# A change to a kernel

A Trainium2 kernel in raw Bass. Each change is traced through the code before it is run; then its result is given, and at the end why.

## The inputs

From the reference program:

~~~python
D_MODEL = 2048
BATCH = 1
SEQ = 256
DEPTH = 1
HEAD_DIM = 64
N_MIXERS = 4
HEADS_PER_MIXER = 8
GROUP_WIDTH = HEADS_PER_MIXER * HEAD_DIM
MIX_WIDTH = N_MIXERS * GROUP_WIDTH
N_HEADS_TOTAL = N_MIXERS * HEADS_PER_MIXER
SCALE = HEAD_DIM ** -0.5
REL_BUCKETS = 32
REL_MAX_DIST = 2048
DILATED_CONFIGS = ((128, 1), (512, 4), (2048, 16))
SWA_WINDOW = 128
SWA_KV_HEADS = 2
MOBA_BLOCK = 256
MOBA_TOPK = 3
NSA_KV_HEADS = 2
NSA_CMP_BLOCK = 32
NSA_CMP_STRIDE = 16
NSA_CMP_HIDDEN = 128
NSA_SLC_BLOCK = 64
NSA_SLC_TOPN = 16
NSA_WINDOW = 512
BAND_BLOCK = 128
QUERY_CHUNK = 64
N_EXPERTS = 16
N_EXPERT_GROUPS = 4
TOPK_GROUPS = 1
TOPK_EXPERTS = 2
D_EXPERT = 512
NORM_EPS = 1e-6
NEG_INF = -1e30
KV_B = SWA_KV_HEADS * HEAD_DIM
KV_D = NSA_KV_HEADS * HEAD_DIM
IN_COLS = sum(IN_SIZES)
D_HYENA = D_MODEL // 2
HYENA_GROUPS = 8
HYENA_ORDER = 2
HYENA_SHORT = 3
FILTER_EMB = 33
FILTER_ORDER = 64
FAST_DECAY = 0.3
SLOW_DECAY = 1.5
DECAY_TARGET = 1e-2
MOD_SHIFT = 0.0
N_DIR = 2
def setup_inputs(seed=0):
    out = dict(first_inputs(seed))
    for name, value in second_inputs(seed + 1).items():
        if name != "x":
            out[name + "_2"] = value
    return out
def setup_inputs(seed=0):
    import zlib
    import numpy as np
    out = dict(_drawn_inputs(seed))
    spreads = {}
    factors = {'norm1_g': 5.647, 'nsa_pe_k': 2.715, 'sinks': 8.0, 'mix_norm_g': 7.234, 'norm2_g': 4.425}
    for name, (base, spread) in spreads.items():
        noise = np.random.default_rng([zlib.crc32(name.encode()), seed]).standard_normal(out[name].shape)
        drawn = base * np.exp(spread * noise) if base else spread * noise
        out[name] = __import__('jax').numpy.asarray(drawn.astype(out[name].dtype))
    for name, factor in factors.items():
        out[name] = (out[name] * factor).astype(out[name].dtype)
    return out
~~~

## The kernel

This version passes the check below. Parts that the changes do not touch are left out, as marked.

~~~python
import math
from contextlib import ExitStack
import numpy as np
import concourse.bass as bass
from concourse import mybir
F32 = mybir.dt.float32
F32R = mybir.dt.float32r
ACT = mybir.ActivationFunctionType
ALU = mybir.AluOpType
AX = mybir.AxisListType.X
P = 128
T = 256
TH = T // P
D = 2048
DC = D // P
HD = 64
NH = 8
UNIT = 2048
HALF = UNIT // 2
ARENA = 14400
SLOTS = 4
# ... lines 22 to 26 left out
N_CMP = 15
# ... lines 28 to 31 left out
TWO_PI = (6.28125, 0.0019350051879882812, 3.0199159819e-07)
# ... lines 33 to 39 stand in the diff
]
NORMS = [("h1", 16), ("mixA", 4), ("mixC", 4), ("mixB", 4), ("mixD", 4), ("hm", 16), ("x1", 0), ("h2", 16), ("hf", 16), ("y", 0)]
def norm_count(name, kind, n):
    for other, tiles in NORMS:
        if other == name:
            return n
        n += {"sq": 2, "ms": 1, "rt": 1, "xh": 2 * (tiles > 0), "t": tiles // 2, "f": tiles // 4, "hi": tiles // 4,
              "lo": tiles // 4}[kind]
FFN_TILES = (16, 16, 12)
BASE, UNITS = {}, 0
# ... lines 50 to 63 left out
def shape_tables():
# ... lines 65 to 101 left out
    lo, hi = math.log(1e-2) / 1.5, math.log(1e-2) / 0.3
# ... lines 103 to 109 left out
        self.engine, self.sem, self.n, self.off = engine, sem, 0, 0
# ... lines 111 to 119 left out
def two_blocks(nc, d, out):
    with ExitStack() as ctx:
        def sb(name, shape, dt=F32):
            return ctx.enter_context(nc.sbuf_tensor(name, shape, dt))
        raw = sb("raw", [P, SLOTS, UNIT])
# ... lines 125 to 129 left out
        r_hi = sb("r_hi", [P, 16, T], F32R)
        r_lo = sb("r_lo", [P, 16, T], F32R)
        n_hi = sb("n_hi", [P, DC, 24], F32R)
        n_lo = sb("n_lo", [P, DC, 24], F32R)
        cols = sb("cols", [P, NCOLS])
        tab = sb("tab", [P, NTAB])
        ones = sb("ones", [P, P])
# ... lines 137 to 143 stand in the diff
        def at(off, *shape, parts=P):
            assert off + int(np.prod(shape)) <= ARENA
            v = arena[0:parts, off:off + int(np.prod(shape))]
            if len(shape) == 2:
                v = v.rearrange("p (a b) -> p a b", a=shape[0])
            if len(shape) == 3:
                v = v.rearrange("p (a b c) -> p a b c", a=shape[0], b=shape[1])
            return v
        ident = tab[:, TAB_ID:TAB_ID + P]
        flip = tab[:, TAB_FLIP:TAB_FLIP + P]
# ... lines 154 to 159 stand in the diff
        brow = nc.dram_tensor("bias_rows", (32, 384), F32, kind="Internal").ap()
        kf_dram = nc.dram_tensor("filters", (4, P, 5 * 512), F32, kind="Internal").ap()
        sems = {}
        def sem(name):
            if name not in sems:
                sems[name] = ctx.enter_context(nc.semaphore(name))
            return sems[name]
        landed = [sem(f"landed{s}") for s in range(SLOTS)]
        ada_done, hi_ready, lo_ready, half_done = sem("ada_done"), sem("hi_ready"), sem("lo_ready"), sem("half_done")
        mod_ready = sem("mod_ready")
# ... lines 170 to 173 left out
        qT, kT, v_a = at(0, 8, T, parts=64), at(2048, 8, T, parts=64), at(4096, TH, 512)
        smk, smv = at(2048, 5, 2, T), at(4608, 3, 2, P)
        toep = at(5376, 8, T)
        mix = at(7424, TH, 512)
        prob, pT = at(9216, 2, 384), at(9984, 2, 384)
        blocks = at(10752, 2, 16 * 30)
        hidc, kc, vc = at(11712, 2, 30), at(11772, 2, N_CMP, parts=64), at(11808, 2, HD, parts=N_CMP)
        cs, cp = at(11936, 8, 2, 16), at(12192, 8, 2, 16)
        cpT = at(12448, 512)
        mixf = at(12960, 4, T)
        mix_junk = at(12960, TH, 512)
        w1v, w2c, peT = at(5376, 16, P), at(13984, 2, HD), at(14112, 2, 32, parts=64)
        w1k = at(0, 16, P)
        xhat, hf = at(0, TH, D), at(4096, DC, T)
        row = at(8192, D)
        diag = at(10240, 2, P)
        acc = at(0, TH, D)
# ... lines 191 to 208 left out
        def group_base(phase):
            return BASE[phase] // SLOTS
        def run_groups(engine, phase, body, per_iter=1, before=None, after=None):
# ... lines 212 to 230 left out
        def _(sp):
            first = 0
            for s in range(SLOTS):
                sp.dma_start(raw[:, s, :], d["stream"][s]).then_inc(landed[s], 16)
            sp_units = d["stream"]
            with sp.Fori(1, ADA_UNITS // SLOTS) as g:
                for s in range(SLOTS):
                    sp.wait_ge(ada_done, 4 * g + s - 3)
                    sp.dma_start(raw[:, s, :], sp_units[bass.ds(4 * g + s, 1)].rearrange("a p n -> (a p) n"))\
                        .then_inc(landed[s], 16)
            for s in range(SLOTS):
                sp.wait_ge(ada_done, ADA_UNITS - 3 + s)
                sp.dma_start(raw[:, s, :], sp_units[ADA_UNITS + s]).then_inc(landed[s], 16)
            with sp.Fori(1, UNITS // SLOTS) as g:
                for s in range(SLOTS):
                    sp.wait_ge(lo_ready, 8 * g + 2 * s - 6)
# ... lines 247 to 257 stand in the diff
        @block.gpsimd
        def _(pool):
            def load(name, *pairs):
                for dst, src in pairs:
                    pool.dma_start(dst, src).then_inc(sem(name), 16)
# ... lines 263 to 270 left out
            x_rows = d["x"].rearrange("(h p) n -> p h n", p=P)
# ... lines 272 to 274 left out
            with pool.Fori(0, 4) as b:
# ... lines 276 to 278 left out
                pool.wait_ge(sem("spectrum_out"), 5 * b + 5)
                pool.dma_start(kf_dram[bass.ds(b, 1)].rearrange("a p n -> (a p) n"), at(F_KO, 2560))\
                    .then_inc(sem("kf_stored"), 16)
                pool.wait_ge(sem("kf_stored"), 16 * b + 16)
# ... lines 283 to 304 stand in the diff
            pool.wait_ge(sem("x_moe"), 2)
            load("ld_rowg", (row, d["final_g"].partition_broadcast(P)))
            pool.wait_ge(sem("seq_t"), 12)
            load("ld_dftz", (at(2560, 2048), d["dft_z"]))
# ... lines 309 to 318 left out
        def _(act):
            def hi(g, k):
                s, static = (k // 2) % SLOTS, isinstance(g, int)
                if k % 2 == 0:
                    act.wait_ge(landed[s], 16 * (ADA_UNITS // SLOTS + 1) + 16 * (g + k // 8))
                if not (static and 8 * g + k < 4):
                    act.wait_ge(half_done, 8 * g + (k - 3))
                act.activation(w_hi[:, k % 4, :], raw[:, s, (k % 2) * HALF:(k % 2 + 1) * HALF], ACT.Copy)\
                    .then_inc(hi_ready, 1)
# ... lines 328 to 331 left out
            def phase(name, step=None, per_iter=1):
                def body(g, i, final):
                    for k in range(8 * per_iter):
                        if not (final and k + 3 >= 8 * per_iter):
                            hi(g, k + 3)
                        if step:
                            step(g, i, k)
                run_groups(act, name, body, per_iter)
            def done(g, k):
                act.wait_ge(half_done, 8 * g + (k + 1))
            def copy(dst, src):
                return act.activation(dst, src, ACT.Copy)
# ... lines 344 to 348 left out
            with act.Fori(0, 4) as b:
                for n in range(4):
# ... lines 351 to 380 stand in the diff
                    if k == 7:
                        done(g, k)
# ... lines 383 to 389 stand in the diff
                        act.wait_ge(sem("att_max"), a + 1)
                        if a >= 2:
                            act.wait_ge(sem("att_t"), a - 1)
                        if sink:
                            act.activation(stat[:, 128 + 2 * (t % 4):130 + 2 * (t % 4)], stat[:, 8 + 2 * (t % 2):10 + 2 * (t % 2)],
                                           ACT.Exp, bias=stat[:, 32 + t:33 + t]).then_inc(sem("sink_exp"), 1)
                        for h, (lo, w) in enumerate(((0, 128), (128, 256))):
                            act.activation(prob[:, t % 2, lo:lo + w], ps[:, t % 2, lo:lo + w], ACT.Exp,
                                           scale=SCALE, bias=stat[:, 8 + 2 * (t % 2) + h:9 + 2 * (t % 2) + h],
                                           accum_out=stat[:, 120 + 2 * (t % 4) + h:121 + 2 * (t % 4) + h]).then_inc(sem("att_p"), 1)
                    if t >= 1:
                        a = first + t - 1
                        act.wait_ge(sem("att_t"), a + 1)
# ... lines 403 to 418 stand in the diff
                u = k // 2
                done(g, k)
                if u < 5:
                    copy(smk[0:64, u, 0, :], ps[0:64, u % 4, 0:T]).then_inc(sem("small_out"), 1)
                    copy(smk[0:64, u, 1, :], ps[64:128, u % 4, 0:T]).then_inc(sem("small_out"), 1)
                elif u == 7:
                    for h in range(TH):
# ... lines 426 to 431 stand in the diff
                act.wait_ge(sem("cmp_hidden"), n + 1)
                act.activation(hidc[:, n, :], ps[:, n, 0:30], ACT.Gelu_apprx_tanh).then_inc(sem("hid_act"), 1)
# ... lines 434 to 445 stand in the diff
                    act.wait_ge(sem("cmp_pv"), r)
                copy(cpT[0:N_CMP, :], ps[0:N_CMP, 6, :]).then_inc(sem("cmp_pt"), 1)
            exps(24, 16, False)
# ... lines 449 to 454 left out
            copy(n_hi[:, :, 0:16], at(ro, DC, 16)).then_inc(sem("router_hi"), 1)
            act.wait_ge(sem("logits"), 1)
            act.activation(at(ro + 272, TH, 16), ps[:, 6:8, 0:16], ACT.Sigmoid).then_inc(sem("affinity"), 1)
            def expert_step(g, i, k):
                u = k // 2
                if k == 0:
                    load_mod(late_slot, i + ADA_UNITS)
                if u >= 8 or k % 4 == 0 or k % 4 == 2:
                    return
                f = u // 2
                if k % 4 == 1:
                    done(g, k)
                    act.wait_ge(sem("moe_pair"), 4 * i + f + 1)
                    act.activation(g_act[:, f % 2, :], ps[:, u % 4, 0:T], ACT.Silu).then_inc(sem("moe_silu"), 1)
                else:
                    act.wait_ge(sem("moe_pair"), 4 * i + f + 3)
                    copy(r_hi[:, f, :], hid[:, f % 2, :]).then_inc(sem("moe_hi"), 1)
# ... lines 472 to 498 left out
            for h in range(8):
                act.wait_ge(sem("ysgu_f"), h + 1)
                copy(r_hi[:, 8 + h, :], yf[:, h % 2, :]).then_inc(sem("ysgu_hi"), 1)
            def sigmoid(dst, name):
                def step(g, i, k):
# ... lines 504 to 511 left out
            def merged_hi(g, i, k):
                act.wait_ge(sem("merged_f"), 8 * i + k + 5)
                copy(h_hi[:, bass.ds(8 * i + k, 1), :], mf[:, k % 2:k % 2 + 1, :]).then_inc(sem("merged_hi"), 1)
# ... lines 515 to 517 left out
            for part in range(3):
                def ffn_step(g, i, k, part=part):
# ... lines 520 to 525 left out
                    elif k % 4 == 3:
                        act.wait_ge(sem("ffn_pair"), 2 * i + (n0 + f + 3))
                        copy(r_hi[:, bass.ds(2 * i + f, 1), :], hid[:, f:f + 1, :]).then_inc(sem("ffn_hi"), 1)
                phase(f"ffn_in{part}", ffn_step)
                phase(f"ffn_down{part}")
            norm("y", ("cols_added", 2 + 20), spread=False)
# ... lines 532 to 547 stand in the diff
                            step(g, i, k)
                before = (lambda i: ch.enter(i, links)) if links else None
                run_groups(dve, name, body, per_iter, before, ch.leave if links else None)
            def done(g, k):
                dve.wait_ge(half_done, 8 * g + (k + 1))
# ... lines 553 to 555 left out
            def modulation(g):
                if not (isinstance(g, int) and g == 0):
                    dve.wait_ge(mod_ready, g)
# ... lines 559 to 563 left out
                dve.tensor_tensor(mod[:, bass.ds(4 * g, 4)], mod_sums, cols[:, bass.ds(4 * g + COLS["ada_b"], 4)], ALU.add)\
                    .then_inc(mod_ready, 1)
            def late_modulation(i):
                n = i + ADA_UNITS
                dve.wait_ge(mod_ready, i + ADA_UNITS // 4)
# ... lines 569 to 572 left out
                dve.tensor_tensor(mod[:, bass.ds(n, 1)], mod_sums[:, 0:1], cols[:, bass.ds(n + COLS["ada_b"], 1)], ALU.add)\
                    .then_inc(mod_ready, 1)
# ... lines 575 to 593 left out
            with dve.Fori(0, 4) as b:
# ... lines 595 to 613 left out
                for n in range(5):
                    dve.wait_ge(sem("spectrum_mm"), 5 * b + n + 1)
                    dve.tensor_tensor(at(F_KO + 512 * n, 512), ps[:, (0, 1, 2, 3, 5)[n], :], at(F_RN, 512), ALU.mult)\
                        .then_inc(sem("spectrum_out" if n in (2, 3) else "spectrum_cos"), 1)
                dve.wait_ge(sem("spectrum_cos"), 3 * b + 3)
                for n in (0, 1, 4):
                    o = at(F_KO + 512 * n, 512)
                    dve.tensor_tensor(o, o, at(F_HB, 512), ALU.add).then_inc(sem("spectrum_out"), 1)
                modulation(4 * b + 7)
# ... lines 623 to 628 stand in the diff
                ch(dve.reciprocal(stat[:, 6:8], stat[:, 4:6]))
                if not spread:
                    return
# ... lines 632 to 637 stand in the diff
                                      dst[0][:, first + c:first + c + 4, :].bitcast(F32), ALU.subtract)\
                        .then_inc(sem("norm_lo"), 1)
                for c in range(tiles):
                    if c % 2 == 0:
                        dve.wait_ge(sem("norm_t"), norm_count(name, "t", c // 2 + 1))
# ... lines 643 to 647 left out
                    if c % 4 == 3:
                        ins.then_inc(sem("norm_f"), 1)
                        dve.wait_ge(sem("norm_f"), norm_count(name, "f", c // 4 + 1))
# ... lines 651 to 657 left out
            norm("h1", gain=gain, bias=mod[:, 0:DC])
            dve.wait_ge(sem("narrow_hi"), 1)
            dve.tensor_tensor(n_lo[:, :, :], at(12960, DC, 24), n_hi[:, :, :].bitcast(F32), ALU.subtract)\
# ... lines 661 to 667 stand in the diff
                        b = t % 2
# ... lines 669 to 679 left out
                    if t >= 2:
# ... lines 681 to 683 left out
                        den = rden = stat[:, 120 + 2 * four:122 + 2 * four]
                        if sink:
                            dve.wait_ge(sem("sink_exp"), t - 1)
# ... lines 687 to 692 stand in the diff
                                      rden[:, half:half + 1], None, ALU.mult).then_inc(sem("att_out"), 1)
# ... lines 694 to 710 stand in the diff
                for par in range(2):
                    for part in range(2):
                        src = smk[0:64, 1 + n, :, 16 * part:16 * part + 240].rearrange("p g (n b) -> p b g n", b=16)
                        dst = blocks[64 * par:64 * par + 64, n, 240 * part:240 * part + 240]\
                            .rearrange("p (r g n) -> p r g n", r=8, g=2)
                        pe_v = peT[:, n, 16 * part:16 * part + 16].rearrange("p (r q) -> p q r", q=2)[:, par, :]
                        dve.tensor_tensor(dst, src[:, par:16:2, :, :],
                                          pe_v.unsqueeze(2).unsqueeze(3).broadcast_to([64, 8, 2, N_CMP]), ALU.add)\
# ... lines 719 to 728 stand in the diff
                         .broadcast_to([P, 8, 2, N_CMP]) for o in (TAB_CADD, TAB_C01))
            ch(dve.tensor_scalar(v15(cs), v15(ps[:, 7, 0:256].rearrange("p (a b c) -> p a b c", a=8, b=2)), SCALE, None, ALU.mult))
            ch(dve.tensor_tensor(v15(cs), v15(cs), add, ALU.add))
            cm, cden = stat[:, 48:64], stat[:, 64:80]
# ... lines 733 to 738 stand in the diff
            ch(dve.tensor_reduce(cden.rearrange("p (a b) -> p a b", a=8), v15(cp), AX, ALU.add))
            ch(dve.tensor_scalar(cden, cden, TINY, None, ALU.max))
            ch(dve.reciprocal(cden, cden))
            dve.wait_ge(sem("gates_ready"), 1)
# ... lines 743 to 745 left out
            for q in range(2):
                dve.wait_ge(sem("cmp_pv"), 2 * q + 2)
                w = cden.rearrange("p (a b) -> p a b", a=8)[:, 4 * q:4 * q + 4, :].unsqueeze(3).broadcast_to([P, 4, 2, HD])
                dve.tensor_tensor(mix[:, :, 256 * q:256 * q + 256].rearrange("p t (h n) -> p h t n", h=4),
                                  ps[:, 4 + q, :].rearrange("p (h t n) -> p h t n", h=4, t=2), w, ALU.mult)\
                    .then_inc(sem("att_out"), 1)
            def nsa_out(a, n, b, rden):
# ... lines 753 to 756 left out
                dve.wait_ge(sem("att_out"), 50 if branch == 1 else 50 + 2 * h + 2)
                for half in range(TH):
                    o = mix[:, half, h * HD:(h + 1) * HD]
# ... lines 760 to 766 stand in the diff
                        dve.wait_ge(sem("row_mm"), DC * n + c - 1)
                    dve.tensor_scalar(diag[:, c % 2, :], ident, mod[:, section * DC + c:section * DC + c + 1], None, ALU.mult)\
                        .then_inc(sem("diag_ready"), 1)
                for q in range(4):
                    dve.wait_ge(sem("row_mm"), DC * n + 4 * q + 4)
# ... lines 772 to 777 stand in the diff
                    if not r or u % per_cb != per_cb - 1:
# ... lines 779 to 830 left out
            ch(dve.tensor_tensor(comb[:, :, :], sel.rearrange("p (h e) -> p h e", h=2),
# ... lines 832 to 844 stand in the diff
                    f = k // 4
                    done(g, k)
                    dve.wait_ge(sem("moe_silu"), 4 * i + (f + 1))
                    dve.tensor_tensor(hid[:, f % 2, :], g_act[:, f % 2, :], ps[:, u % 4, 0:T], ALU.mult)\
                        .then_inc(sem("moe_pair"), 1)
                if u >= 8 and k % 2:
                    cb = u - 8
                    done(g, k)
                    for h in range(TH):
                        o = acc[:, h, cb * 512:(cb + 1) * 512]
                        ins = dve.scalar_tensor_tensor(o, ps[:, 4 + 2 * (cb % 2) + h, :], comb[:, h, bass.ds(i, 1)], o,
                                                       ALU.mult, ALU.add)
                        if h == 0:
                            ch(ins)
# ... lines 859 to 865 stand in the diff
                ch(dve.tensor_tensor(acc[:, h, :], acc[:, h, :], row, ALU.mult))
# ... lines 867 to 975 left out
        def _(pe):
            def mm(o, a, b, start=True, stop=True):
                return pe.matmul(o, a, b, start=start, stop=stop)
# ... lines 979 to 984 left out
            H = lambda c, a=0, b=T: (h_hi[:, c, a:b], h_lo[:, c, a:b])
            R = lambda c, a=0, b=T: (r_hi[:, c, a:b], r_lo[:, c, a:b])
            def phase(name, step, per_iter=1):
                def body(g, i, final):
                    for k in range(8 * per_iter):
                        pe.wait_ge(lo_ready, 8 * g + (k + 1))
                        step(g, i, k).then_inc(half_done, 1)
                run_groups(pe, name, body, per_iter)
            def feature_major(k, o, src=H):
                for j in range(8):
                    c = (k % 2) * 8 + j
                    ins = three(o, w(k, j * P, P), src(c), c == 0, c == DC - 1)
                return ins
            def token_major(k, kq, n_kq, bank, src):
                for j in range(2):
                    c = 4 * kq + (k % 2) * 2 + j
                    for h in range(TH):
                        ins = three(ps[:, bank + h, :], src(c, h * P, (h + 1) * P), w(k, j * 512, 512), c == 0, c == 4 * n_kq - 1)
                return ins
            def fm_phase(name, free=None, per=4):
                def step(g, i, k):
                    if k % 2 == 0 and free:
                        free(i, k // 2)
                    return feature_major(k, ps[:, k // 2, 0:T])
                phase(name, step)
# ... lines 1010 to 1012 left out
            for n, (wo, kk, src) in enumerate(((F_W1, 33, F_ZT), (F_W2, 64, F_H), (F_W3, 64, F_H))):
                if n:
                    pe.wait_ge(sem("sin_out"), n)
                mm(ps[0:64, 5, 0:T], at(wo, 64, parts=kk), at(src, T, parts=kk)).then_inc(sem("mlp_mm"), 1)
# ... lines 1017 to 1034 left out
            def turn(name, tiles=DC, xh=xhat):
                pe.wait_ge(sem("norm_xh"), norm_count(name, "xh", 2))
                for p in range(tiles // 2):
                    if p >= 4:
                        pe.wait_ge(sem("norm_f"), norm_count(name, "f", (p - 4) // 2 + 1))
                    for c in range(2):
                        for h in range(TH):
                            ins = pe.transpose(ps[:, p % 4, c * T + h * P:c * T + (h + 1) * P],
                                               xh[:, h, (2 * p + c) * P:(2 * p + c + 1) * P], ident)
                    ins.then_inc(sem("norm_t"), 1)
            turn("h1")
            pe.wait_ge(sem("norm_lo"), norm_count("h1", "lo", 4))
# ... lines 1047 to 1053 stand in the diff
                        if a >= 2:
                            pe.wait_ge(sem("att_p"), 2 * (a - 1))
                        q, kt, bias = qT[:, t % 8, :], keys(t), toep[:, t % 8, :]
# ... lines 1057 to 1059 left out
                        mm(ps[:, b, 128:384], flip, bias, False, True).then_inc(sem("att_s"), 1)
# ... lines 1061 to 1068 left out
                    if t >= 2:
                        a, b = first + t - 2, t % 2
                        pe.wait_ge(sem("att_pt"), a + 1)
                        if t >= 4:
                            pe.wait_ge(sem("att_out"), out_count(a - 2))
                        v0, v1 = values(t - 2)
# ... lines 1075 to 1080 stand in the diff
            def shared(kk, vv):
                return (lambda t: smk[0:64, kk, (t % 8) // 4, :],
                        lambda t: tuple(smv[:, vv, h, ((t % 8) // 4) * HD:((t % 8) // 4 + 1) * HD] for h in range(2)))
# ... lines 1084 to 1103 stand in the diff
                    return feature_major(k, ps[:, u % 4, 0:T])
# ... lines 1105 to 1111 left out
            def narrow(n, ready, name):
                for r in ready:
                    pe.wait_ge(sem(r), 1)
                for h in range(TH):
                    for c in range(DC):
# ... lines 1117 to 1123 stand in the diff
                for r in range(16):
                    ins = mm(ps[:, n, 0:30], w1[:, r, :], blocks[:, n, 30 * r:30 * r + 30], r == 0, r == 15)
                ins.then_inc(sem("cmp_hidden"), 1)
            pe.wait_ge(sem("hid_act"), 2)
            mm(ps[0:64, 2, 0:30], w2c[:, 0, :], hidc[:, 0, :])
            for g in range(2):
# ... lines 1130 to 1149 stand in the diff
                    h, half = 2 * r + j // 2, j % 2
                    ins = pe.transpose(ps[0:N_CMP, 6, j * P:(j + 1) * P], cp[:, h, half, 0:N_CMP], ident)
                ins.then_inc(sem("cmp_t"), 1)
                pe.wait_ge(sem("cmp_pt"), r + 1)
                for j in range(4):
                    n, h = 4 * r + j, 2 * r + j // 2
                    ins = mm(ps[:, 4 + n // 8, (n % 8) * HD:(n % 8 + 1) * HD], cpT[0:N_CMP, j * P:(j + 1) * P], vc[:, h // 4, :])
# ... lines 1157 to 1164 stand in the diff
                for c in range(DC):
                    pe.wait_ge(sem("diag_ready"), DC * n + c + 1)
                    mm(ps[:, 4 + c // 4, (c % 4) * P:(c % 4 + 1) * P], ones[:, :], diag[:, c % 2, :]).then_inc(sem("row_mm"), 1)
                pe.wait_ge(sem("row_ready"), 4 * n + 4)
            spread_row(0)
            def column_blocks(name, first, per_cb, src):
                def step(g, i, k):
                    u = k // 2
                    cb, kq = divmod(u, per_cb)
                    if k % 2 == 0 and kq == 0:
                        pe.wait_ge(sem("cols_added"), 2 * i + (first + cb + 1))
# ... lines 1176 to 1179 left out
            pe.wait_ge(sem("norm_lo"), norm_count("hm", "lo", 4))
            narrow(16, ("router_hi", "router_lo"), "logits")
            pe.wait_ge(sem("affinity"), 1)
            def expert_step(g, i, k):
                u = k // 2
                if u < 8:
                    if k % 4 == 0:
# ... lines 1187 to 1194 stand in the diff
            phase("moe", expert_step, per_iter=3)
# ... lines 1196 to 1198 left out
            pe.wait_ge(sem("norm_lo"), norm_count("h2", "lo", 4))
            fm_phase("hyena", lambda i, s: pe.wait_ge(sem("conv_out"), 4 * i + (s + 1)))
# ... lines 1201 to 1250 left out
            def branch(name, first_chunk, credit):
                def step(g, i, k):
# ... lines 1253 to 1261 left out
            fm_phase("gate_sgu", lambda i, s: pe.wait_ge(sem("sg2_out"), 4 * i + (s + 1)))
# ... lines 1263 to 1267 left out
            pe.wait_ge(sem("norm_lo"), norm_count("hf", "lo", 4))
# ... lines 1269 to 1276 left out
def _layout(a):
    c = np.ascontiguousarray
    lay = lambda v: v.reshape(-1, P).T
    def fm(w):
        return [w[:, j:j + P].reshape(DC, P, P).transpose(1, 0, 2).reshape(P, UNIT) for j in range(0, w.shape[1], P)]
    def rows(w):
        return [w[:, j:j + P].T for j in range(0, w.shape[1], P)]
    def tm(w):
        return [w[r:r + 512, j:j + 512].reshape(4, P, 512).transpose(1, 0, 2).reshape(P, UNIT)
                for j in range(0, w.shape[1], 512) for r in range(0, w.shape[0], 512)]
    def br(w):
        return [w[:, j:j + 2 * P].reshape(8, P, 2, P).transpose(1, 2, 0, 3).reshape(P, UNIT) for j in range(0, w.shape[1], 2 * P)]
    win = a["w_in"][0]
# ... lines 1290 to 1299 stand in the diff
    w2 = a["w_in_2"][0]
    units += fm(w2[:, 0:3072]) + fm(w2[:, 3072:4096]) + tm(w2[:, 4096:5120])
    units += fm(w2[:, 5120:7168]) + br(a["w_branch_hyena_2"][0]) + fm(w2[:, 7168:9216]) + br(a["w_branch_sgu_2"][0])
# ... lines 1303 to 1347 left out
~~~

## The check

Each version is built for the chip and then run in the instruction-level simulator with its race detector on. The run must end, and the outputs must be finite and agree with the reference within bounds. A version can fail by a data race, a semaphore race, a deadlock, NaN or inf, wrong values, a read of memory that it has not written, or a refusal by the build. The simulator fills memory that was never written with NaN and refuses most reads of bytes that still belong to an earlier tile.

## Change 1, to the kernel above

~~~diff
--- before.py
+++ after.py
@@ -33,7 +33,7 @@
 ADA_UNITS = 5 * DC
 LATE_UNITS = DC
 PHASES = [
-    ("a_q", 4), ("a_k", 4), ("a_v", 4), ("c_q", 4), ("c_k", 4), ("c_v", 4), ("small", 8), ("b_q", 4),
+    ("a_q", 4), ("a_k", 4), ("a_v", 4), ("c_q", 4), ("c_k", 4), ("c_v", 4), ("b_q", 4), ("small", 8),
     ("d_q", 4), ("mix_out", 16), ("moe", 12 * N_EXP), ("hyena", 24), ("sgu_u", 8), ("sgu_v", 8),
     ("gate_hy", 16), ("branch_hy", 8), ("gate_sgu", 16), ("branch_sgu", 8), ("out2", 16),
     ("ffn_in0", 32), ("ffn_down0", 16), ("ffn_in1", 32), ("ffn_down1", 16), ("ffn_in2", 24), ("ffn_down2", 12),
@@ -137,7 +137,6 @@
         mod = sb("mod", [P, 6 * DC])
         gain = sb("gain", [P, DC])
         stat = sb("stat", [P, 160])
-        itest = sb("itest", [P, 1], mybir.dt.int32)
         gates = sb("gates", [P, TH, 24])
         comb = sb("comb", [P, TH, N_EXP])
         arena = sb("arena", [P, ARENA])
@@ -154,6 +153,7 @@
         def col(name, n=1):
             return cols[:, COLS[name]:COLS[name] + n]
         c_row = x[:, 1, :]
+        qT2, toep2 = x[0:64, 0, :].rearrange("p (h t) -> p h t", h=8), x[:, 1, :].rearrange("p (h t) -> p h t", h=8)
         late_slot, late_c = at(4096, UNIT), at(6144, D)
         mod_sums = stat[:, 144:148]
         ps = ctx.enter_context(nc.psum_tensor("ps", [P, 8, 512], F32))
@@ -247,11 +247,6 @@
                     sp.dma_start(raw[:, s, :],
                                  sp_units[bass.ds(ADA_UNITS + 4 * g + s, 1)].rearrange("a p n -> (a p) n"))\
                         .then_inc(landed[s], 16)
-            sp.wait_ge(sem("itest"), 1)
-            tile = nc.values_load(itest[0:1, 0:1], engines=(mybir.EngineType.SP,), min_val=0, max_val=15)
-            sp.wait_ge(lo_ready, 2 * UNITS)
-            sp.dma_start(raw[:, 0, :], sp_units[bass.ds(tile * 12, 1)].rearrange("a p n -> (a p) n")).then_inc(sem("extra"), 16)
-            sp.wait_ge(sem("extra"), 16)
             sp.wait_ge(sem("y_ready"), 2)
             sp.dma_start(out.rearrange("b (h p) n -> p (b h) n", p=P), x[:, :, :]).then_inc(sem("y_stored"), 16)
             sp.wait_ge(sem("y_stored"), 16)
@@ -283,22 +278,22 @@
             pool.wait_ge(sem("brow_stored"), 16)
             pool.wait_ge(sem("kf_stored"), 64)
             load("ld_narrow", (at(12960, DC, 24), d["w_gate_nsa"]))
-            pool.wait_ge(mod_ready, ADA_UNITS // 4)
-            load("ld_x", (x[:, 1, :], x_rows[:, 1, :]))
             pool.wait_ge(sem("norm_lo"), norm_count("h1", "lo", 4))
-            def toeplitz(m):
+            def toeplitz(m, toep):
                 src = bass.AP(tensor=brow.tensor, offset=8 * m * 384, ap=[[1, P], [384, 8], [1, T]])
-                load("ld_toep", (toep, src))
-            toeplitz(0)
+                load("ld_toep" if m in (0, 3) else "ld_toep2", (toep, src))
+            toeplitz(0, toep)
+            toeplitz(2, toep2)
             load("ld_sink", (stat[:, 32:40], d["sinks"].partition_broadcast(P)))
-            pool.wait_ge(sem("att_out"), 16 * 1)
-            toeplitz(2)
             pool.wait_ge(sem("att_out"), 16 * 2)
+            toeplitz(1, toep2)
             load("ld_cmp", (w1k, d["w1k"]), (w1v, d["w1v"]), (w2c, d["w2kv"]), (peT, d["pe"]))
             pool.wait_ge(sem("cmp_hidden"), 2)
-            toeplitz(1)
+            toeplitz(3, toep)
             pool.wait_ge(sem("att_out"), 16 * 3)
-            toeplitz(3)
+            load("ld_x", (x[:, 1, :], x_rows[:, 1, :]))
+            pool.wait_ge(sem("att_out"), 82)
+            load("ld_x", (x[:, 0, :], x_rows[:, 0, :]))
             pool.wait_ge(sem("norm_lo"), norm_count("hm", "lo", 4))
             load("ld_c", (late_c, d["c_row"].partition_broadcast(P)))
             load("ld_router", (at(ro, DC, 16), d["router_w"]), (at(ro + 256, 16), d["router_bias"].partition_broadcast(P)))
@@ -351,30 +346,37 @@
                     act.wait_ge(sem("taps_ready"), 4 * b + n + 1)
                     act.activation(at(F_ABS + 512 * n, 512), at(F_TAPS + 512 * n, 512), ACT.Abs).then_inc(sem("abs_ready"), 1)
             def norm(name, ready, width=D, src=x, spread=True, dst=h_hi, tiles=DC, f=hf, junk=xhat, first=0):
+                norm_root(name, ready, width, src, junk)
+                if spread:
+                    norm_hi(name, dst, tiles, f, first)
+            def norm_root(name, ready, width, src, junk):
                 act.wait_ge(sem(ready[0]), ready[1])
                 for h in range(TH):
                     act.activation(junk[:, h, 0:width], src[:, h, 0:width], ACT.Square,
                                    accum_out=stat[:, h:h + 1]).then_inc(sem("norm_sq"), 1)
                 act.wait_ge(sem("norm_ms"), norm_count(name, "ms", 1))
                 act.activation(stat[:, 4:6], stat[:, 2:4], ACT.Sqrt).then_inc(sem("norm_rt"), 1)
-                if spread:
-                    for c in range(0, tiles, 4):
-                        act.wait_ge(sem("norm_f"), norm_count(name, "f", c // 4 + 1))
-                        copy(dst[:, first + c:first + c + 4, :], f[:, c:c + 4, :]).then_inc(sem("norm_hi"), 1)
-            act.wait_ge(sem("ld_x"), 32)
-            norm("h1", ("kf_stored", 64))
+            def norm_hi(name, dst, tiles, f, first):
+                for c in range(0, tiles, 4):
+                    act.wait_ge(sem("norm_f"), norm_count(name, "f", c // 4 + 1))
+                    copy(dst[:, first + c:first + c + 4, :], f[:, c:c + 4, :]).then_inc(sem("norm_hi"), 1)
+            act.wait_ge(mod_ready, ADA_UNITS // 4)
+            act.dma_start(x[:, 1, :], d["x"].rearrange("(h p) n -> p h n", p=P)[:, 1, :]).then_inc(sem("ld_x1"), 16)
+            act.wait_ge(sem("ld_x"), 16)
+            act.wait_ge(sem("ld_x1"), 16)
+            norm("h1", ("spectrum_out", 20))
             act.wait_ge(sem("ld_narrow"), 16)
             copy(n_hi[:, :, :], at(12960, DC, 24)).then_inc(sem("narrow_hi"), 1)
             for k in range(3):
                 hi(0, k)
-            def heads_out(dst, sem_name):
+            def heads_out(dst, sem_name, bank=lambda s: s):
                 def step(g, i, k):
                     if k % 2 == 0:
                         return
                     done(g, k)
                     s = k // 2
-                    copy(dst[:, 2 * s, :], ps[0:64, s, 0:T]).then_inc(sem(sem_name), 1)
-                    copy(dst[:, 2 * s + 1, :], ps[64:128, s, 0:T]).then_inc(sem(sem_name), 1)
+                    copy(dst[:, 2 * s, :], ps[0:64, bank(s), 0:T]).then_inc(sem(sem_name), 1)
+                    copy(dst[:, 2 * s + 1, :], ps[64:128, bank(s), 0:T]).then_inc(sem(sem_name), 1)
                 return step
             def values_out(sem_name):
                 def step(g, i, k):
@@ -383,7 +385,9 @@
                         for h in range(TH):
                             copy(v_a[:, h, :], ps[:, 4 + h, :]).then_inc(sem(sem_name), 1)
                 return step
-            def exps(first, n, sink):
+            def exps(first, n, sink, beside=None, dst=None):
+                if beside:
+                    g, heads = group_base(beside), heads_out(dst, "q_out", lambda s: 6 + s % 2)
                 for t in range(n + 1):
                     if t < n:
                         a = first + t
@@ -403,16 +407,20 @@
                         if a >= 2:
                             act.wait_ge(sem("att_pv"), a - 1)
                         copy(pT[:, (t - 1) % 2, :], ps[:, 2 + (t - 1) % 2, 0:384]).then_inc(sem("att_pt"), 1)
+                        if beside:
+                            heads(g, 0, t - 1)
+                    if beside and t < 8:
+                        hi(g, t + 3)
             phase("a_q", heads_out(qT, "q_out"))
             phase("a_k", heads_out(kT, "k_out"))
             phase("a_v", values_out("v_out"))
-            exps(0, 8, False)
-            norm("mixA", ("att_out", 16), 512, mix, True, r_hi, 4, mixf, mix_junk, 0)
-            phase("c_q", heads_out(qT, "q_out"))
+            exps(0, 8, False, "c_q", qT2)
+            norm_root("mixA", ("att_out", 16), 512, mix, mix_junk)
             phase("c_k", heads_out(kT, "k_out"))
+            norm_hi("mixA", r_hi, 4, mixf, 0)
             phase("c_v", values_out("v_out"))
-            exps(8, 8, False)
-            norm("mixC", ("att_out", 32), 512, mix, True, r_hi, 4, mixf, mix_junk, 8)
+            exps(8, 8, False, "b_q", qT)
+            norm_root("mixC", ("att_out", 32), 512, mix, mix_junk)
             def small_out(g, i, k):
                 if k % 2 == 0:
                     return
@@ -426,6 +434,7 @@
                         copy(smv[:, :, h, :], ps[:, 4 + h, 0:3 * P].rearrange("p (a b) -> p a b", a=3))\
                             .then_inc(sem("small_out"), 1)
             phase("small", small_out, per_iter=2)
+            norm_hi("mixC", r_hi, 4, mixf, 8)
             act.wait_ge(sem("gate_sum"), 1)
             act.activation(gates[:, :, :], ps[:, 6:8, 0:24], ACT.Sigmoid).then_inc(sem("gates_ready"), 1)
             for n in range(2):
@@ -434,12 +443,11 @@
             act.wait_ge(sem("cmp_kv"), 1)
             copy(kc, ps[0:64, 2, 0:30].rearrange("p (a b) -> p a b", a=2)).then_inc(sem("kc_ready"), 1)
             copy(vc, ps[0:N_CMP, 3, 0:128].rearrange("p (a b) -> p a b", a=2)).then_inc(sem("kc_ready"), 1)
-            phase("b_q", heads_out(qT, "q_out"))
-            exps(16, 8, True)
-            norm("mixB", ("att_out", 48), 512, mix, True, r_hi, 4, mixf, mix_junk, 4)
-            phase("d_q", heads_out(qT, "q_out"))
+            exps(16, 8, True, "d_q", qT2)
+            norm_root("mixB", ("att_out", 48), 512, mix, mix_junk)
             act.wait_ge(sem("cmp_max"), 1)
             act.activation(cp[:, :, :, 0:N_CMP], cs[:, :, :, 0:N_CMP], ACT.Exp).then_inc(sem("cmp_exp"), 1)
+            norm_hi("mixB", r_hi, 4, mixf, 4)
             for r in range(4):
                 act.wait_ge(sem("cmp_t"), r + 1)
                 if r >= 1:
@@ -532,16 +540,16 @@
         @block.vector
         def _(dve):
             ch = Chain(dve, sem("dve_chain"))
-            ch(dve.memset(stat[:, 150:151], 3.0))
-            dve.tensor_copy(itest[:, :], stat[:, 150:151]).then_inc(sem("itest"), 1)
             def lo(g, k):
                 s = (k // 2) % SLOTS
                 dve.wait_ge(hi_ready, 8 * g + (k + 1))
                 dve.tensor_tensor(w_lo[:, k % 4, :], raw[:, s, (k % 2) * HALF:(k % 2 + 1) * HALF],
                                   w_hi[:, k % 4, :].bitcast(F32), ALU.subtract).then_inc(lo_ready, 1)
-            def phase(name, step=None, per_iter=1, links=0):
+            def phase(name, step=None, per_iter=1, links=0, early=None):
                 def body(g, i, final):
                     for k in range(8 * per_iter):
+                        if early:
+                            early(i, k)
                         if not (final and k + 3 >= 8 * per_iter):
                             lo(g, k + 3)
                         if step:
@@ -623,6 +631,10 @@
             ch.leave(4)
             dve.wait_ge(mod_ready, ADA_UNITS // 4)
             def norm(name, width=D, src=x, spread=True, dst=(h_hi, h_lo), tiles=DC, f=hf, xh=xhat, first=0, gain=None, bias=None):
+                norm_unit(name, width, src, spread, xh)
+                if spread:
+                    norm_split(name, dst, tiles, f, first, gain, bias)
+            def norm_unit(name, width, src, spread, xh):
                 dve.wait_ge(sem("norm_sq"), norm_count(name, "sq", 2))
                 dve.tensor_scalar(stat[:, 2:4], stat[:, 0:2], 1.0 / width, EPS, ALU.mult, ALU.add).then_inc(sem("norm_ms"), 1)
                 dve.wait_ge(sem("norm_rt"), norm_count(name, "rt", 1))
@@ -632,6 +644,7 @@
                 for h in range(TH):
                     dve.tensor_scalar(xh[:, h, 0:width], src[:, h, 0:width], stat[:, 6 + h:7 + h], None, ALU.mult)\
                         .then_inc(sem("norm_xh"), 1)
+            def norm_split(name, dst, tiles, f, first, gain, bias):
                 def low(c):
                     dve.wait_ge(sem("norm_hi"), norm_count(name, "hi", c // 4 + 1))
                     dve.tensor_tensor(dst[1][:, first + c:first + c + 4, :], f[:, c:c + 4, :],
@@ -661,7 +674,7 @@
                 .then_inc(sem("narrow_lo"), 1)
             for k in range(3):
                 lo(0, k)
-            def scores(first, n, sink, out_of):
+            def scores(first, n, sink, out_of, beside=None):
                 for t in range(n + 2):
                     a = first + t
                     if t < n:
@@ -687,6 +700,8 @@
                             ch(dve.tensor_tensor(den, den, stat[:, 128 + 2 * four:130 + 2 * four], ALU.add))
                         ch(dve.reciprocal(rden, den))
                         out_of(a, t - 2, b, rden)
+                    if beside and t < 8:
+                        lo(group_base(beside), t + 3)
             def head_out(a, h, b, rden):
                 for half in range(TH):
                     dve.tensor_scalar(mix[:, half, h * HD:(h + 1) * HD], ps[:, 4 + b, half * HD:(half + 1) * HD],
@@ -694,17 +709,20 @@
             phase("a_q")
             phase("a_k")
             phase("a_v")
-            scores(0, 8, False, head_out)
-            def mixer_norm(m, name, count):
+            scores(0, 8, False, head_out, "c_q")
+            def mixer_unit(name, count):
                 dve.wait_ge(sem("att_out"), count)
-                norm(name, 512, mix, True, (r_hi, r_lo), 4, mixf, mix, 4 * m, gain=col("mixg", 16)[:, 4 * m:4 * m + 4])
-            mixer_norm(0, "mixA", 16)
-            phase("c_q")
+                norm_unit(name, 512, mix, True, mix)
+            def mixer_split(m, name):
+                norm_split(name, (r_hi, r_lo), 4, mixf, 4 * m, col("mixg", 16)[:, 4 * m:4 * m + 4], None)
+            mixer_unit("mixA", 16)
             phase("c_k")
+            mixer_split(0, "mixA")
             phase("c_v")
-            scores(8, 8, False, head_out)
-            mixer_norm(2, "mixC", 32)
+            scores(8, 8, False, head_out, "b_q")
+            mixer_unit("mixC", 32)
             phase("small", per_iter=2)
+            mixer_split(2, "mixC")
             dve.wait_ge(sem("ld_cmp"), 64)
             dve.wait_ge(sem("small_out"), 12)
             for n in range(2):
@@ -719,10 +737,8 @@
                             .then_inc(sem("blocks_ready"), 1)
             dve.wait_ge(sem("ld_sink"), 16)
             ch(dve.tensor_scalar(stat[:, 40:48], stat[:, 32:40], -1.0, None, ALU.mult))
-            phase("b_q")
-            scores(16, 8, True, head_out)
-            mixer_norm(1, "mixB", 48)
-            phase("d_q")
+            scores(16, 8, True, head_out, "d_q")
+            mixer_unit("mixB", 48)
             dve.wait_ge(sem("cmp_s"), 1)
             v15 = lambda v: v[:, :, :, 0:N_CMP]
             add, keep = (tab[:, o:o + 32].rearrange("p (a b) -> p a b", a=2)[:, :, 0:N_CMP].unsqueeze(1)
@@ -733,6 +749,7 @@
             ch(dve.tensor_reduce(cm.rearrange("p (a b) -> p a b", a=8), v15(cs), AX, ALU.max, negate=True))
             bc = cm.rearrange("p (a b) -> p a b", a=8).unsqueeze(3).broadcast_to([P, 8, 2, N_CMP])
             dve.tensor_tensor(v15(cs), v15(cs), bc, ALU.add).then_inc(sem("cmp_max"), 1)
+            mixer_split(1, "mixB")
             dve.wait_ge(sem("cmp_exp"), 1)
             dve.tensor_tensor(v15(cp), v15(cp), keep, ALU.mult).then_inc(sem("cmp_p"), 1)
             dve.wait_ge(sem("cmp_p"), 1)
@@ -760,7 +777,8 @@
                     dve.scalar_tensor_tensor(o, ps[:, 4 + b, half * HD:(half + 1) * HD], rden[:, half:half + 1], o,
                                              ALU.mult, ALU.add).then_inc(sem("att_out"), 1)
             scores(24, 16, False, nsa_out)
-            mixer_norm(3, "mixD", 82)
+            mixer_unit("mixD", 82)
+            mixer_split(3, "mixD")
             def gate_row(section, n):
                 for c in range(DC):
                     if c >= 2:
@@ -772,6 +790,7 @@
                     dve.tensor_copy(row[:, q * 512:(q + 1) * 512], ps[:, 4 + q, :]).then_inc(sem("row_ready"), 1)
                 dve.wait_ge(sem("row_ready"), 4 * n + 4)
             gate_row(2, 0)
+            dve.wait_ge(sem("ld_x"), 48)
             def add_cols(first, per_cb, gated=False):
                 def step(g, i, k):
                     u, r = divmod(k, 2)
@@ -832,13 +851,14 @@
                                  wsum.unsqueeze(2).broadcast_to([P, 2, 16]), ALU.mult))
             dve.wait_ge(sem("acc_zero"), 1)
             dve.wait_ge(sem("c_ready"), 2)
-            def expert_step(g, i, k):
-                u = k // 2
+            def hidden_lo(i, k):
                 if k in (4, 8, 12, 16):
                     f = k // 4 - 1
                     dve.wait_ge(sem("moe_hi"), 4 * i + (f + 1))
                     dve.tensor_tensor(r_lo[:, f, :], hid[:, f % 2, :], r_hi[:, f, :].bitcast(F32), ALU.subtract)\
                         .then_inc(sem("moe_lo"), 1)
+            def expert_step(g, i, k):
+                u = k // 2
                 if k == 10:
                     late_modulation(i)
                 if u < 8 and k % 4 == 3:
@@ -859,7 +879,7 @@
                         else:
                             ins.then_inc(sem("down_out"), 1)
                             dve.wait_ge(sem("down_out"), 4 * i + (cb + 3))
-            phase("moe", expert_step, per_iter=3, links=4)
+            phase("moe", expert_step, per_iter=3, links=4, early=hidden_lo)
             dve.wait_ge(mod_ready, ADA_UNITS // 4 + LATE_UNITS)
             gate_row(5, 1)
             for h in range(TH):
@@ -1047,7 +1067,7 @@
             fm_phase("a_q")
             fm_phase("a_k", lambda i, s: pe.wait_ge(sem("q_out"), 2 * s + 2))
             phase("a_v", lambda g, i, k: token_major(k, k // 2, 4, 4, H))
-            def attend(first, n, keys, values):
+            def attend(first, n, keys, values, qT, toep, beside=None):
                 for t in range(n + 2):
                     if t < n:
                         a, b = first + t, t % 2
@@ -1075,6 +1095,11 @@
                         mm(ps[:, 4 + b, 0:HD], pT[:, b, 0:P], v0)
                         mm(ps[:, 4 + b, HD:2 * HD], pT[:, b, P:2 * P], v0, True, False)
                         mm(ps[:, 4 + b, HD:2 * HD], pT[:, b, 2 * P:3 * P], v1, False, True).then_inc(sem("att_pv"), 1)
+                    if beside and t < 8:
+                        if t in (4, 6):
+                            pe.wait_ge(sem("q_out"), first + 8 + t - 2)
+                        pe.wait_ge(lo_ready, 8 * group_base(beside) + t + 1)
+                        feature_major(t, ps[:, 6 + t // 2 % 2, 0:T]).then_inc(half_done, 1)
             def out_count(a):
                 return 2 * a + 2 if a < 24 else 2 * a + 4
             own = (lambda t: kT[:, t, :], lambda t: (v_a[:, 0, t * HD:(t + 1) * HD], v_a[:, 1, t * HD:(t + 1) * HD]))
@@ -1084,20 +1109,21 @@
             pe.wait_ge(sem("k_out"), 8)
             pe.wait_ge(sem("v_out"), 2)
             pe.wait_ge(sem("ld_toep"), 16)
-            attend(0, 8, *own)
+            attend(0, 8, *own, qT, toep, "c_q")
+            fm_phase("c_k")
+            pe.wait_ge(sem("k_out"), 12 + 2)
             turn("mixA", 4, mix)
+            phase("c_v", lambda g, i, k: token_major(k, k // 2, 4, 4, H))
             pe.wait_ge(sem("norm_f"), norm_count("mixA", "f", 1))
-            fm_phase("c_q")
-            fm_phase("c_k", lambda i, s: pe.wait_ge(sem("q_out"), 8 + 2 * s + 2))
-            phase("c_v", lambda g, i, k: token_major(k, k // 2, 4, 4, H))
             pe.wait_ge(sem("k_out"), 16)
+            pe.wait_ge(sem("q_out"), 16)
             pe.wait_ge(sem("v_out"), 4)
-            pe.wait_ge(sem("ld_toep"), 32)
-            attend(8, 8, *own)
-            turn("mixC", 4, mix)
-            pe.wait_ge(sem("norm_f"), norm_count("mixC", "f", 1))
+            pe.wait_ge(sem("ld_toep2"), 16)
+            attend(8, 8, *own, qT2, toep2, "b_q")
             def small_step(g, i, k):
                 u = k // 2
+                if k == 10:
+                    pe.wait_ge(sem("att_out"), 32)
                 if u < 5:
                     if k == 8:
                         pe.wait_ge(sem("small_out"), 2)
@@ -1117,7 +1143,11 @@
                         ins = three(ps[:, 6 + h, 0:n], H(c, h * P, (h + 1) * P), (n_hi[:, c, 0:n], n_lo[:, c, 0:n]),
                                     c == 0, c == DC - 1)
                 ins.then_inc(sem(name), 1)
+            pe.wait_ge(sem("small_out"), 10)
+            turn("mixC", 4, mix)
+            pe.wait_ge(sem("q_out"), 24)
             narrow(24, ("narrow_hi", "narrow_lo"), "gate_sum")
+            pe.wait_ge(sem("norm_f"), norm_count("mixC", "f", 1))
             pe.wait_ge(sem("ld_cmp"), 64)
             for n, w1 in enumerate((w1k, w1v)):
                 pe.wait_ge(sem("blocks_ready"), 4 * n + 4)
@@ -1130,20 +1160,16 @@
                 ins = mm(ps[0:N_CMP, 3, g * HD:(g + 1) * HD], hidc[:, 1, g * N_CMP:(g + 1) * N_CMP], w2c[:, 1, :])
             ins.then_inc(sem("cmp_kv"), 1)
             pe.wait_ge(sem("kc_ready"), 2)
-            fm_phase("b_q")
-            pe.wait_ge(sem("q_out"), 24)
-            pe.wait_ge(sem("ld_toep"), 48)
-            attend(16, 8, *shared(0, 0))
-            turn("mixB", 4, mix)
-            pe.wait_ge(sem("norm_f"), norm_count("mixB", "f", 1))
-            fm_phase("d_q")
+            pe.wait_ge(sem("ld_toep2"), 32)
+            pe.wait_ge(sem("gates_ready"), 1)
+            attend(16, 8, *shared(0, 0), qT, toep2, "d_q")
             pe.wait_ge(sem("q_out"), 32)
-            pe.wait_ge(sem("gates_ready"), 1)
             for h in range(8):
                 for half in range(TH):
                     o = (2 * h + half) * 16
-                    ins = mm(ps[:, 7, o:o + N_CMP], qT[:, h, half * P:(half + 1) * P], kc[:, h // 4, :])
+                    ins = mm(ps[:, 7, o:o + N_CMP], qT2[:, h, half * P:(half + 1) * P], kc[:, h // 4, :])
             ins.then_inc(sem("cmp_s"), 1)
+            turn("mixB", 4, mix)
             pe.wait_ge(sem("cmp_p"), 1)
             for r in range(4):
                 for j in range(4):
@@ -1157,8 +1183,9 @@
                 ins.then_inc(sem("cmp_pv"), 1)
             pe.wait_ge(sem("att_out"), 50)
             slc, win = shared(3, 1), shared(4, 2)
-            pe.wait_ge(sem("ld_toep"), 64)
-            attend(24, 16, lambda t: (slc if t < 8 else win)[0](t), lambda t: (slc if t < 8 else win)[1](t))
+            pe.wait_ge(sem("ld_toep"), 32)
+            pe.wait_ge(sem("norm_f"), norm_count("mixB", "f", 1))
+            attend(24, 16, lambda t: (slc if t < 8 else win)[0](t), lambda t: (slc if t < 8 else win)[1](t), qT2, toep)
             turn("mixD", 4, mix)
             pe.wait_ge(sem("norm_lo"), norm_count("mixD", "lo", 1))
             def spread_row(n):
@@ -1187,8 +1214,8 @@
                         pe.wait_ge(sem("moe_pair"), 4 * i + (k // 4 + 1))
                     return feature_major(k, ps[:, u % 4, 0:T])
                 cb = u - 8
-                if k == 16:
-                    pe.wait_ge(sem("moe_lo"), 4 * i + 4)
+                if k in (16, 17):
+                    pe.wait_ge(sem("moe_lo"), 4 * i + (2 if k == 16 else 4))
                 if k % 2 == 0:
                     pe.wait_ge(sem("down_out"), 4 * i + (cb + 1))
                 return token_major(k, 0, 1, 4 + 2 * (cb % 2), R)
@@ -1290,10 +1317,10 @@
     o = np.cumsum([0, 512, 512, 512, 512, 128, 128, 512, 512, 512, 512, 128, 128, 128, 128, 128, 128, 24])
     sec = [win[:, o[i]:o[i + 1]] for i in range(17)]
     mod_units = rows(a["ada_w"][0])
-    units = mod_units[:ADA_UNITS] + fm(sec[0]) + fm(sec[1]) + tm(sec[2]) + fm(sec[6]) + fm(sec[7]) + tm(sec[8])
+    units = mod_units[:ADA_UNITS] + fm(sec[0]) + fm(sec[1]) + tm(sec[2]) + fm(sec[6]) + fm(sec[7]) + tm(sec[8]) + fm(sec[3])
     for i in (4, 10, 11, 12, 14, 5, 13, 15):
         units += fm(sec[i])
-    units += fm(sec[3]) + fm(sec[9]) + tm(a["w_out"][0])
+    units += fm(sec[9]) + tm(a["w_out"][0])
     for e in range(N_EXP):
         g, u = fm(a["exp_w_gate"][0, e]), fm(a["exp_w_up"][0, e])
         units += [t for pair in zip(g, u) for t in pair] + tm(a["exp_w_down"][0, e])
~~~

### Trace

1. Hunks in order.
- PHASES: `b_q` moves ahead of `small`. `_layout` must follow.
- `itest` buffer, its DVE writes and the SP `extra` load are removed.
- `qT2` = `x[0:64,0,:]` and `toep2` = `x[:,1,:]` are added.
- Pool: toeplitz takes a destination and has two semaphores, `ld_toep` for m 0 and 3, `ld_toep2` for m 2 and 1. x rows are reloaded at att_out 48 and 82.
- ACT: norm is split into `norm_root` and `norm_hi`. x row 1 is loaded from the ACT queue under `ld_x1`. h1 waits on `spectrum_out` 20 in place of `kf_stored` 64. `exps` can carry a q projection through banks 6 and 7.
- DVE: norm is split, `scores` carries `lo`, `early=hidden_lo` is added for moe, and there is a wait `ld_x` 48.
- PE: `attend` takes qT, toep and beside. c_q runs beside A, b_q beside C, d_q beside B. Turns are moved. The moe wait becomes 2 at k 16 and 4 at k 17.
- `_layout`: `fm(sec[3])` moves before the small units.

2. Stream order. PHASES is now c_v, b_q, small, d_q. The units are `tm(sec[8]) + fm(sec[3])`, then the eight small ones, then `fm(sec[9])`. These agree. The removed SP block held both the only printed wait on `itest` and both uses of `extra`, and the DVE increment is gone too. No wait is orphaned.

3. x as scratch. x is first read in h1 by ACT Square and DVE `norm_xh`. Pool loads `toep2` only after `norm_lo` 4 of h1. DVE reached that count after PE transposes that waited on `norm_xh`, and DVE had waited on `norm_sq`. Both readers are therefore finished. c_row is overwritten by the ACT DMA after `mod_ready` 20, the same threshold the removed Pool load used. ACT then waits for `ld_x` 16 and `ld_x1` 16, and each is met by one load.

4. x returned. `toep2` serves C (m=2) and B (m=1). Row 1 is reloaded at att_out 48, when B is finished. `qT2` serves C, the compressed scores and D. Row 0 is reloaded at att_out 82 = 48 + 2 + 32, all of D. ld_x then counts 16, 32, 48, and DVE waits for 48 before the residual phases. A lower count is not used for these reloads, so they close.

5. Toeplitz counts. A waits `ld_toep` 16. C waits `ld_toep2` 16, and the next load on that semaphore is issued only after att_out 32. B waits for 32. D waits `ld_toep` 32, issued after cmp_hidden 2. `toep` is 5376 to 7424, shared with w1v. w1v arrives after att_out 32 (A is long done), and toeplitz(3) follows both hidden products. This closes.

6. Interleaved c_q, first = 0. At t=0 PE waits lo_ready 8g+1 and writes bank 6. ACT at t=2 runs heads(g,0,1) and copies bank 6 to heads 0 and 1, so q_out goes 8 to 10. At t=2 and 3 PE fills bank 7. At t=4 it wants 0+8+2 = 10 before reusing bank 6, and at t=6 it wants 12 before bank 7. ACT reaches t=4 at its own pace: its att_max wait there depends on scores issued earlier in PE's t=4 body, before the q_out wait. No cycle appears. The w slots: hi(g,t+3) at t=7 is hi(g,10), whose half_done wait is 8g+7, and PE supplies it in trip 6. This closes.

7. Banks around the moved turns. c_k uses 0 to 3. turn mixA uses 0 and 1 after k_out 14, which covers s = 0, 1, 2. c_v uses 4 and 5 after turn waited on norm_xh, which follows att_out 16. turn mixC waits small_out 10. narrow uses 6 and 7 after q_out 24. In B, cmp_s uses bank 7 after q_out 32, and norm_f mixB precedes attend(24) in bank 0. These are ordered.

8. Where b_q lands. `exps(8, 8, False, "b_q", qT)` writes `qT = at(0, 8, T, parts=64)`, arena columns 0 to 2048, partitions 0 to 63. Who else writes there before B reads? `w1k = at(0, 16, P)`: 16 × 128 = 2048 columns, the same 0 to 2048, on all 128 partitions. Pool issues `load("ld_cmp", (w1k, d["w1k"]), ...)` after `pool.wait_ge(sem("att_out"), 16 * 2)`. In the old order b_q was projected after cmp_kv, when w1k was dead. Now qT is filled during C and must survive until `attend(16, 8, ..., qT, toep2, "d_q")`.

9. Is the DMA at least ordered with the ACT copies? ACT trip t=8: it waits att_t 16, copies pT and increments att_pt to 16, then runs heads(g,0,7), which writes qT heads 6 and 7 (columns 1536 to 2048) and takes q_out to 24. PE trip t=9 needs att_pt 16 and att_out 28, then issues att_pv 16. DVE trip t=9 waits for att_pv and raises att_out to 32. Nothing in that chain waits on q_out 23 or 24: PE's last wait inside the loop is at t=6, for 8+8+4 = 20. DVE's `lo` at t=7 depends on hi(g,10), which ACT issued before its t=8 trip. So att_out 32 can be reached while the last two copies are pending, and Pool's w1k DMA writes those bytes unordered with ACT. This is a write-write race on SBUF.

10. The other heads. Heads 0 to 5 are copied by ACT trip t=6, before att_pt 16, so the DMA comes after them in order and replaces the queries. PE waits `ld_cmp` 64 and then attends B with weights in place of q. B's output would be wrong even without the race detector.

11. h1's changed wait. `kf_stored` 64 guarded the store that reads F_KO, and ACT's Square now writes xhat, columns 0 to 4096, after spectrum_out 20 only. The value of F_KO is left out, so this stays open. A clash would also be a race.

12. moe. `early` runs `hidden_lo` before `lo(g,k+3)`. At k=4 it waits moe_hi 4i+1, which ACT raises after moe_pair 4i+3. DVE itself gives the pair's silu product at k=3, in its previous trip. At k 16, PE needs moe_lo 4i+2, since chunks 0 and 1 are read, and at k 17 it needs 4i+4. This matches token_major's c = 0,1 then 2,3.

13. Weighing. The overlap of qT and w1k is certain. It shows first as an unordered pair, ACT's copies of heads 6 and 7 against the w1k DMA, which no semaphore orders on any schedule. Wrong B queries come behind it. The forecast is a data race, with wrong values as the alternative if the detector misses the pair.

Verdict before the run: it fails with a data race (chance of passing: 4 in 100).

### Result

The version failed with a data race.

~~~text
RaceCondition: Single-core race (core 0)
WRITE(arena) without proper synchronization with prior op WRITE(arena) which is Activation instruction #184, but this WRITE is only synchronized with Activation instructions through #182. The current op is SDMA packets on SWDGE queue 0 (qPoolDynamic) engines 0,1,2,3,4,5,6,7,8,9,10,11,12,13,14,15 (#34 on engine 0).
Prior Instruction I-634 : ACT Activation out=[dt.float32@arena_set+1792:[[14400, 64], [1, 256]]] in=[dt.float32@ps_set+265728:[[4096, 64], [1, 256]], 0, 1, 0] func=ActivationFunctionType.Copy  update:S[q_out]++1
Current Instruction I-224 :  PL DMACopy out=[dt.float32@arena_set:[[14400, 128], [1, 2048]]] in=[dt.float32@in_w1k_set:[[2048, 128], [1, 2048]]] queue=qPoolDynamic mode=Copy oob_is_err=True cce_op=AluOpType.bypass single_packet=False ant_dge_precooked=False  update:S[ld_cmp]+=16
~~~

## Trying a fix

Steps 8 and 9 found this fault. The prior write I-634 is ACT's `q_out` copy at arena column 1792, head 7 of b_q; the current I-224 is the `w1k` DMA over columns 0 to 2048, synchronized only through Activation #182, not #184. `w1k` needs columns outside `qT`, since waiting alone would still erase B's queries.

~~~diff
--- before.py
+++ after.py
@@ -184,5 +184,5 @@
         mix_junk = at(12960, TH, 512)
         w1v, w2c, peT = at(5376, 16, P), at(13984, 2, HD), at(14112, 2, 32, parts=64)
-        w1k = at(0, 16, P)
+        w1k = x[:, 0, :].rearrange("p (a b) -> p a b", a=16)
         xhat, hf = at(0, TH, D), at(4096, DC, T)
         row = at(8192, D)
~~~

Row 0 of `x` has the same 128 by 2048 extent. `att_out` 32 puts C's last `qT2` read before the DMA, and ACT waits for `cmp_hidden` 2 before d_q fills `qT2` again, so `qT` keeps B's queries. No count changes and the arena shrinks nowhere. The remaining risk is a second fault that the early stop hid in B, D or the expert phase; the printed waits there appear to close. Chance of passing: 82 in 100.

The patched version passed the check.

The run confirms that with `w1k` in row 0 of `x` the race is gone and no second fault shows in the simulator; the patched version was not run on a chip. The patch cures the fault, because the load and the b_q copies no longer share bytes. It adds no wait and gives up no overlap of the change; row 0 of `x` only gets one more temporary use.

## Why change 1 failed

A buffer filled ahead of its use has to own its bytes from the first early write to the last read, and a load's wait orders it only after what the awaited count follows. Both halves come from the code: `att_out` 32 does not follow the last two b_q copies, and B's reads come later still. Before the change `phase("b_q", ...)` stood after the compressed products, when `w1k` was dead.

A chip would be harmed, by the code's own order: heads 0 to 5 are always written before the DMA, so B would multiply weights in place of queries (not run).

The trace in hindsight. Steps 8 and 9 decide the case and hold: the first found the shared bytes, the second the missing order. PE's last `q_out` wait in the loop is 8 + 8 + 4 = 20, while the last two copies bring 23 and 24. Step 10, the lost queries of heads 0 to 5, follows from the code, but no run shows it.

Step 11 rested on the left-out value of F_KO. The patched version keeps `norm("h1", ("spectrum_out", 20))`, so the check found no race there; that settles nothing about a chip. Step 4's first `ld_x` count and step 12's starting `moe_pair` count also rest on left-out lines. The patched version keeps both parts.

To carry over. When a projection is moved earlier, list every buffer that overlays its destination between the new write and the last read. For each other write into those bytes, a load included, check one of two things: either it and every read of what it wrote are ordered before the first early copy, or it is ordered after the destination's last reader.
